# A change to a kernel

A Trainium2 kernel in raw Bass for eight cores. Each change is traced through the code before it is run; then its result is given, and at the end why.

## The reference

~~~python
import jax, jax.numpy as jnp
from jax import lax
import numpy as np
D_MODEL = 1024
BATCH = 8
SEQ = 4096
DEPTH = 2
D_MIX = D_MODEL
D_FOURIER = D_MIX // 2
F_GROUPS = 4
F_GROUP_DIM = D_FOURIER // F_GROUPS
D_GLA_V = D_MIX - D_FOURIER
GLA_HEADS = 4
DV_HEAD = D_GLA_V // GLA_HEADS
DK_HEAD = DV_HEAD // 2
D_GLA_K = GLA_HEADS * DK_HEAD
GATE_RANK = 16
GATE_LOGIT_NORMALIZER = 16.0
CHUNK = 64
D_FF = -(-8 * D_MODEL // (3 * 256)) * 256
EPS = 1e-6
IN_SIZES = (D_FOURIER, D_GLA_K, D_GLA_K, D_GLA_V, D_GLA_V, GATE_RANK, GATE_RANK)
IN_COLS = sum(IN_SIZES)
IN_OFFSETS = tuple(int(o) for o in np.cumsum(IN_SIZES)[:-1])
def rmsnorm(x, w):
    xf = x.astype(jnp.float32)
    y = xf * lax.rsqrt(jnp.mean(xf * xf, axis=-1, keepdims=True) + EPS)
    return (y * w.astype(jnp.float32)).astype(x.dtype)
def fourier_mix(u):
    b, s, _ = u.shape
    uf = u.astype(jnp.float32).reshape(b, s, F_GROUPS, F_GROUP_DIM)
    y = jnp.fft.fftn(uf, axes=(1, 3), norm="ortho").real
    return y.reshape(b, s, D_FOURIER).astype(u.dtype)
def gla_chunked(q, k, v, log_a):
    b, h, s, dk = q.shape
    dv = v.shape[-1]
    n = s // CHUNK
    q = q.reshape(b, h, n, CHUNK, dk)
    k = k.reshape(b, h, n, CHUNK, dk)
    v = v.reshape(b, h, n, CHUNK, dv)
    cum = jnp.cumsum(log_a.reshape(b, h, n, CHUNK, dk), axis=3)
    cum_last = cum[:, :, :, -1:, :]
    q_e = q * jnp.exp(cum)
    k_e = k * jnp.exp(-cum)
    k_end = k * jnp.exp(cum_last - cum)
    mask = jnp.tril(jnp.ones((CHUNK, CHUNK), dtype=bool))
    att = jnp.where(mask, jnp.einsum('bhnid,bhnjd->bhnij', q_e, k_e), 0.0)
    o_intra = jnp.einsum('bhnij,bhnjv->bhniv', att, v)
    chunk_state = jnp.einsum('bhnjd,bhnjv->bhndv', k_end, v)
    decay = jnp.exp(cum_last[:, :, :, 0, :])
    def step(state, inp):
        dec, cs = inp
        return state * dec[..., None] + cs, state
    init = jnp.zeros((b, h, dk, dv), q.dtype)
    _, prev = lax.scan(step, init, (jnp.moveaxis(decay, 2, 0), jnp.moveaxis(chunk_state, 2, 0)))
    prev = jnp.moveaxis(prev, 0, 2)
    o_inter = jnp.einsum('bhnid,bhndv->bhniv', q_e, prev)
    return (o_intra + o_inter).reshape(b, h, s, dv)
def gla_bidirectional(h_in, qp, kp, vp, gp, af, ab, w_af, b_af, w_ab, b_ab, w_onorm):
    b, s, _ = qp.shape
    dt = qp.dtype
    heads = lambda t, d: t.astype(jnp.float32).reshape(b, s, GLA_HEADS, d).transpose(0, 2, 1, 3)
    q = heads(qp, DK_HEAD) * (DK_HEAD ** -0.5)
    k = heads(kp, DK_HEAD)
    v = heads(vp, DV_HEAD)
    la_f = jax.nn.log_sigmoid((af @ w_af + b_af).astype(jnp.float32)) / GATE_LOGIT_NORMALIZER
    la_b = jax.nn.log_sigmoid((ab @ w_ab + b_ab).astype(jnp.float32)) / GATE_LOGIT_NORMALIZER
    la_f = heads(la_f, DK_HEAD)
    la_b = heads(la_b, DK_HEAD)
    o_fwd = gla_chunked(q, k, v, la_f)
    flip = lambda t: jnp.flip(t, axis=2)
    o_bwd = flip(gla_chunked(flip(q), flip(k), flip(v), flip(la_b)))
    o = (o_fwd + o_bwd).transpose(0, 2, 1, 3)
    o = rmsnorm(o, w_onorm)
    g = jax.nn.silu(gp.astype(jnp.float32)).reshape(b, s, GLA_HEADS, DV_HEAD)
    return (o * g).reshape(b, s, D_GLA_V).astype(dt)
def setup_inputs(seed: int = 0) -> dict:
    key = jax.random.key(seed)
    ks = jax.random.split(key, 16)
    nrm = lambda k, shape, scale: jax.random.normal(k, shape, jnp.float32) * scale
    gain = lambda k: 1.0 + 0.02 * jax.random.normal(k, (DEPTH, D_MODEL), jnp.float32)
    return {
        "x": jax.random.normal(ks[0], (BATCH, SEQ, D_MODEL), jnp.float32),
        "norm_mix_pre": gain(ks[1]),
        "w_in": nrm(ks[2], (DEPTH, D_MODEL, IN_COLS), D_MODEL ** -0.5),
        "w_alpha_fwd": nrm(ks[3], (DEPTH, GATE_RANK, D_GLA_K), GATE_RANK ** -0.5),
        "b_alpha_fwd": nrm(ks[4], (DEPTH, D_GLA_K), 0.1),
        "w_alpha_bwd": nrm(ks[5], (DEPTH, GATE_RANK, D_GLA_K), GATE_RANK ** -0.5),
        "b_alpha_bwd": nrm(ks[6], (DEPTH, D_GLA_K), 0.1),
        "gla_out_norm": 1.0 + 0.02 * jax.random.normal(ks[7], (DEPTH, DV_HEAD), jnp.float32),
        "w_out": nrm(ks[8], (DEPTH, D_MIX, D_MODEL), D_MIX ** -0.5),
        "norm_mix_post": gain(ks[9]),
        "norm_ffn_pre": gain(ks[10]),
        "w_ffn_gate": nrm(ks[11], (DEPTH, D_MODEL, D_FF), D_MODEL ** -0.5),
        "w_ffn_up": nrm(ks[12], (DEPTH, D_MODEL, D_FF), D_MODEL ** -0.5),
        "w_ffn_down": nrm(ks[13], (DEPTH, D_FF, D_MODEL), D_FF ** -0.5),
        "norm_ffn_post": gain(ks[14]),
    }
def reference(x, norm_mix_pre, w_in, w_alpha_fwd, b_alpha_fwd, w_alpha_bwd, b_alpha_bwd,
              gla_out_norm, w_out, norm_mix_post, norm_ffn_pre, w_ffn_gate, w_ffn_up,
              w_ffn_down, norm_ffn_post):
    for l in range(DEPTH):
        h = rmsnorm(x, norm_mix_pre[l])
        p = h @ w_in[l]
        fp, qp, kp, vp, gp, af, ab = jnp.split(p, IN_OFFSETS, axis=-1)
        y_f = fourier_mix(fp)
        y_g = gla_bidirectional(h, qp, kp, vp, gp, af, ab, w_alpha_fwd[l], b_alpha_fwd[l],
                                w_alpha_bwd[l], b_alpha_bwd[l], gla_out_norm[l])
        m = jnp.concatenate([y_f, y_g], axis=-1) @ w_out[l]
        x = x + rmsnorm(m, norm_mix_post[l])
        h2 = rmsnorm(x, norm_ffn_pre[l])
        f = (jax.nn.silu(h2 @ w_ffn_gate[l]) * (h2 @ w_ffn_up[l])) @ w_ffn_down[l]
        x = x + rmsnorm(f, norm_ffn_post[l])
    return x
~~~

## The kernel

This version passes the check below. Parts that the changes do not touch are left out, as marked.

~~~python
import numpy as np
import ml_dtypes
import concourse.bass as bass
import concourse.mybir as mybir
from concourse.bass_utils import run_bass_kernel_spmd
F32 = mybir.dt.float32
BF16 = mybir.dt.bfloat16
AF = mybir.ActivationFunctionType
ALU = mybir.AluOpType
S = 4096
D = 1024
NT = S // 128
DFF = 2816
NF = DFF // 128
INC = 2080
EPS = 1e-6
DEPTH = 2
NG = 2 * NT
ARENA_COLS = 52736
FOLD = [(0, 0), (0, 1), (1, 0), (1, 1), (2, 0), (2, 1), (3, 0), (3, 1)]
# ... lines 21 to 29 stand in the diff
        self.sem = nc.alloc_semaphore(name)
        self.table = {}
        self.plan = plan.get(name)
    def __call__(self, *key):
        self.n += self.step
        self.table[key] = self.n
# ... lines 36 to 41 left out
    def wait_ge(self, sig, *key):
        v = sig.at(*key)
        if self.met.get(sig.name, 0) < v:
            self.met[sig.name] = v
            self.e.wait_ge(sig.sem, v)
def emit(nc, plan):
    sigs = {}
    def sig(name, step=1):
        sigs[name] = Sig(nc, name, plan, step)
        return sigs[name]
    def dma_sigs(name, n):
        return [sig(name + str(i), 16) for i in range(n)]
# ... lines 54 to 63 left out
    w_out = dt_in("w_out", [DEPTH, D, D])
    norm_mix_post = dt_in("norm_mix_post", [DEPTH, D])
    norm_ffn_pre = dt_in("norm_ffn_pre", [DEPTH, D])
    w_gate = dt_in("w_ffn_gate", [DEPTH, D, DFF])
    w_up = dt_in("w_ffn_up", [DEPTH, D, DFF])
    w_down = dt_in("w_ffn_down", [DEPTH, DFF, D])
    norm_ffn_post = dt_in("norm_ffn_post", [DEPTH, D])
# ... lines 71 to 80 left out
    c_mask = dt_in("c_mask", [2, 128, 512])
# ... lines 82 to 88 stand in the diff
    k_d = scratch("k_d", [S, 256], BF16)
# ... lines 90 to 95 stand in the diff
    class Space:
        def __init__(self, lo, hi):
            self.p, self.hi = lo, hi
        def f32(self, cols, parts=128):
            a = self.p
            self.p += cols
            assert self.p <= self.hi, (self.p, self.hi)
            return arena[0:parts, a:a + cols]
        def bf16(self, cols, parts=128):
            a = self.p
            self.p += (cols + 1) // 2
            assert self.p <= self.hi, (self.p, self.hi)
            return arena[0:parts, a:self.p].bitcast(BF16)
        def ring(self, n, cols, dt=F32, parts=128):
            return [self.f32(cols, parts) if dt == F32 else self.bf16(cols, parts) for _ in range(n)]
    R1, R2, R3 = 1600, 17984, 26176
    sp = Space(0, R1)
    identb, onesb = sp.bf16(128), sp.bf16(128)
    nw = sp.f32(32)
    wpost = sp.f32(1024)
# ... lines 116 to 119 left out
    nwv = nw.rearrange("p (l k c) -> p l k c", l=2, k=2)
    sp = Space(R1, R2)
# ... lines 122 to 126 left out
    sp = Space(R2, ARENA_COLS)
# ... lines 128 to 143 left out
    YTs = arena[:, R2:R3].bitcast(BF16).rearrange("p (g s) -> p g s", g=4)
# ... lines 145 to 147 left out
    ygv = ygT.rearrange("p (h s) -> p h s", h=4)
    OTv = OT.rearrange("p (h s) -> p h s", h=4)
    sp = Space(R3, ARENA_COLS)
# ... lines 151 to 158 left out
    R_sg = sp.ring(3, 512, BF16)
    R_ex = sp.ring(2, 256)
    R_lap = sp.ring(3, 256, BF16)
    R_Ek = sp.ring(3, 256)
    R_ke = sp.ring(3, 256, BF16)
    R_EqT = sp.ring(5, 512, F32, 64)
    R_EkT = sp.ring(3, 512, F32, 64)
    R_qeT = sp.ring(6, 512, BF16, 64)
    R_keT = sp.ring(3, 512, BF16, 64)
    R_att = sp.ring(4, 512, BF16)
    R_prev = sp.ring(4, 512, BF16, 64)
    R_tmps = sp.ring(2, 512, F32, 64)
    R_osum = sp.ring(5, 512)
    R_sq = sp.ring(3, 512, BF16)
# ... lines 173 to 197 stand in the diff
        return psum[:, b0 * 512:(b0 + 2) * 512]
    def tok(n):
        return slice(n * 128, (n + 1) * 128)
    def ss_col(l, what, tl):
        c = l * 128 + {"a": 0, "d": 32, "e": 64, "f": 96}[what] + tl
# ... lines 203 to 209 left out
    s_hb = sig("dve_hb")
    s_phase = sig("phase_end")
    s_x = dma_sigs("x_in", 4)
    s_stage = dma_sigs("stage_in", 4)
    s_wact = sig("act_wcast")
    s_wdve = sig("dve_wcast")
# ... lines 216 to 221 left out
    s_tr = sig("pe_tr")
    s_hT = sig("act_hT")
    s_hTe = sig("dve_hT")
# ... lines 225 to 233 left out
    s_psF = sig("pe_wfold")
# ... lines 235 to 245 left out
    s_ex, s_lap, s_EqT, s_EkT, s_Ek = (sig("act_" + n) for n in ("ex", "lap", "EqT", "EkT", "Ek"))
# ... lines 247 to 262 stand in the diff
    s_u = sig("dve_u")
    s_down = sig("pe_down")
# ... lines 265 to 288 left out
    def x_of(l):
        return (x_in, xb_d) if l == 0 else (xb_d, y_out)
# ... lines 291 to 298 left out
    def pe_prog(e):
        w = Waits(e)
        def transposes(l, t, j):
            tp = bank[j % 2].bitcast(BF16)
# ... lines 303 to 317 left out
        for l in range(DEPTH):
            for j in range(4):
                transposes(l, 0, j)
            for t in range(8):
                u = t * 21
                hTv = a_hTv[t % 2]
# ... lines 324 to 335 left out
                if t == 0:
                    block(0)
                    w.wait_ge(s_mz, l)
                    def turn(c):
# ... lines 340 to 343 left out
                        tp = bank[c % 2].bitcast(BF16)
# ... lines 345 to 394 left out
            for u, (r, c, h) in enumerate(SEQ):
# ... lines 396 to 398 left out
                cs = slice(c * 128, (c + 1) * 128)
# ... lines 400 to 425 left out
            for s in range(-2, NG + 13):
# ... lines 427 to 466 left out
                if in_range(gi):
                    dr = gi // NT
# ... lines 469 to 473 left out
                    for h in range(4):
                        i = e.matmul(bank[2][0:64, tok(h)], lhsT=lap[:, h * 64:(h + 1) * 64], rhs=trd, start=True, stop=True)
                    i.then_inc(*s_pc(l, gi))
                gi = s
                if in_range(gi):
                    dr = gi // NT
                    w.wait_ge(s_laT[gi % 4], l, gi)
                    if gi >= 1:
# ... lines 482 to 560 stand in the diff
        def sumsq(l, what, tl, src, junk):
            col = ss_col(l, what, tl)
            e.activation(out=junk, in_=src, func=AF.Square, accum_out=col).then_inc(*s_sq(l, what, tl))
            w.wait_ge(s_sq, l, what, tl)
            e.activation(out=col, in_=col, func=AF.Sqrt, scale=1.0 / D, bias=EPS).then_inc(*s_rms(l, what, tl))
        w.wait_ge(s_ss0)
        w.wait_ge(s_const, 7)
        for l in range(DEPTH):
            def norm_a(t):
                for j in range(4):
                    w.wait_ge(s_x[j], l, t)
                    if t > 0:
                        w.wait_ge(s_tr, l, "a", t - 1, j)
                    sumsq(l, "a", t + 8 * j, a_xt[j], a_hb[j])
            def cast_in(bi):
                lo, hi = WBLK[bi]
                for kk, c in wblk_chunks(bi):
                    if kk % 2:
                        w.wait_ge(s_stage[kk % 4], l, "in", kk)
                        e.activation(out=winv[:, c, lo:hi], in_=a_stage[kk % 4][:, 0:hi - lo], func=AF.Copy, scale=nwv[:, l, 0, c:c + 1]).then_inc(*s_wact(l, "in", kk))
            def hT_a(t):
                for j in range(4):
                    w.wait_ge(s_tr, l, "a", t, j)
                    if t >= 2:
                        w.wait_ge(s_psA, l, (t - 2) * 21 + 20)
                    e.copy(out=a_hTv[t % 2][:, :, j * 128:(j + 1) * 128], in_=bank[j % 2].bitcast(BF16).rearrange("p (c t) -> p c t", c=8)).then_inc(*s_hT(l, t, j))
# ... lines 587 to 637 left out
            for s in range(-2, NG + 13):
# ... lines 639 to 648 left out
                if in_range(gi):
                    dr, n, tk = gi_of(gi)
                    if dr == 0:
                        w.wait_ge(s_po, l, gi)
                        e.copy(out=OTv[:, :, tk], in_=h4(bank[5 + gi % 2])).then_inc(*s_OT(l, gi))
# ... lines 654 to 659 left out
                if in_range(gi):
# ... lines 661 to 663 left out
                    e.copy(out=R_prev[(gi + 1) % 4], in_=state).then_inc(*s_prev(l, gi))
# ... lines 665 to 678 left out
                if in_range(gi):
# ... lines 680 to 682 left out
                    if gi >= 3:
# ... lines 684 to 746 stand in the diff
            col = ss_col(l, what, tl)
            w.wait_ge(s_rms, l, what, tl)
# ... lines 749 to 760 stand in the diff
                for j in range(4):
                    tl = t + 8 * j
                    col = rinv(l, "a", tl)
                    e.tensor_scalar(out=a_hb[j], in0=a_xt[j], scalar1=col, scalar2=None, op0=ALU.mult).then_inc(*s_hb(l, "a", tl))
            def cast_in(bi):
                lo, hi = WBLK[bi]
                for kk, c in wblk_chunks(bi):
                    if kk % 2 == 0:
                        w.wait_ge(s_stage[kk % 4], l, "in", kk)
                        e.tensor_scalar(out=winv[:, c, lo:hi], in0=a_stage[kk % 4][:, 0:hi - lo], scalar1=nwv[:, l, 0, c:c + 1], scalar2=None, op0=ALU.mult).then_inc(*s_wdve(l, "in", kk))
            def bfly(t, lo, hi):
# ... lines 772 to 774 left out
                B, N, A, R = slice(0, 252), slice(252, 256), slice(256, 512), slice(252, 512)
                add, sub = ALU.add, ALU.subtract
# ... lines 777 to 841 left out
            for s in range(-2, NG + 13):
                gi = s - 12
                if in_range(gi) and gi >= NT:
                    dr, n, tk = gi_of(gi)
                    t1 = R_t1[gi % 2]
# ... lines 847 to 850 left out
                    e.tensor_tensor(out=ygv[:, :, tk], in0=h4(t1), in1=h4(R_sg[gi % 3]), op=ALU.mult).then_inc(*s_yg(l, gi))
                gi = s - 9
                if in_range(gi) and gi >= NT:
# ... lines 854 to 858 left out
                    e.tensor_tensor(out=h4(R_osum[gi % 5]), in0=h4(bank[5 + gi % 2]), in1=OTv[:, :, tk], op=ALU.add).then_inc(*s_osum(l, gi))
                gi = s - 6
                if in_range(gi):
# ... lines 862 to 869 left out
                    e.tensor_tensor(out=tmps, in0=state, in1=bank[4][0:64, :], op=ALU.add).then_inc(*s_tmps(l, gi))
# ... lines 871 to 873 left out
                    e.tensor_tensor(out=att, in0=bank[3], in1=mask[:, dr * 512:(dr + 1) * 512], op=ALU.mult).then_inc(*s_att(l, gi))
# ... lines 875 to 878 left out
                    e.tensor_tensor(out=h4(state), in0=h4(tmps), in1=h4(EqT)[:, :, dcol:dcol + 1].to_broadcast([64, 4, 128]), op=ALU.mult).then_inc(*s_state(l, gi))
                gi = s - 4
                if in_range(gi):
                    w.wait_ge(s_EqT, l, gi)
                    w.wait_ge(s_lqk[gi % 4], l, gi, "kt")
                    if gi >= 6:
# ... lines 885 to 923 stand in the diff
                    w.wait_ge(s_up, l, n)
# ... lines 925 to 942 stand in the diff
        for l in range(DEPTH):
            e.memset(YB[:, :, 0, 252:256], 0.0)
# ... lines 945 to 950 stand in the diff
                    e.dma_start(out=qT_d[h].rearrange("d (j t p) -> d j t p", j=4, t=8)[:, :, t, :], in_=qsv[(h % 2) * 64:(h % 2) * 64 + 64, h // 2, :].rearrange("p (j q) -> p j q", j=4)).then_inc(*s_oq(l, t, h))
# ... lines 952 to 961 left out
                    e.dma_start(out=sgT_d[h].rearrange("d (j t p) -> d j t p", j=4, t=8)[:, :, t, :], in_=sgv[:, h, :].rearrange("p (j q) -> p j q", j=4)).then_inc(*s_osg(l, t, h))
# ... lines 963 to 968 stand in the diff
            phase_end(e, w, "pool", l, "B")
            e.dma_start(out=walpha[0:16, 0:256], in_=w_af[l]).then_inc(*s_wal(l, 0))
            e.dma_start(out=walpha[0:16, 256:512], in_=w_ab[l]).then_inc(*s_wal(l, 1))
# ... lines 972 to 977 stand in the diff
                        w.wait_ge(s_state, l, gi - 1)
# ... lines 979 to 983 left out
                if in_range(gi):
# ... lines 985 to 988 left out
                    e.tensor_tensor(out=R_keT[gi % 3], in0=R_kT[gi % 4], in1=R_EkT[gi % 3], op=ALU.mult).then_inc(*s_keT(l, gi))
                    w.wait_ge(s_Ek, l, gi)
                    if gi >= 3:
                        w.wait_ge(s_pk, l, gi - 3)
# ... lines 993 to 1009 stand in the diff
            e.dma_start(out=aT_d[a, 16:17, :], in_=c_ones[0:32, :].rearrange("(o a) b -> o (a b)", o=1)).then_inc(*s_ones(a))
        n = 0
        e.dma_start(out=identb, in_=c_ident).then_inc(*s_const(0))
# ... lines 1013 to 1015 left out
        for l in range(DEPTH):
            e.dma_start(out=nwv[:, l, 0, :], in_=norm_mix_pre[l].rearrange("(c p) -> p c", p=128), allow_slow_non_contiguous=True).then_inc(*s_const(2 + 3 * l))
            e.dma_start(out=nwv[:, l, 1, :], in_=norm_ffn_pre[l].rearrange("(c p) -> p c", p=128), allow_slow_non_contiguous=True).then_inc(*s_const(3 + 3 * l))
            e.dma_start(out=wonorm[:, l:l + 1], in_=gla_on[l].rearrange("(p o) -> p o", o=1), allow_slow_non_contiguous=True).then_inc(*s_const(4 + 3 * l))
        for l in range(DEPTH):
            x_src, x_fin = x_of(l)
            e.dma_start(out=mz, in_=c_mz).then_inc(*s_mz(l))
            def load_x(t):
                for j in range(4):
                    tl = t + 8 * j
                    if t > 0:
                        w.wait_ge(s_hb, l, "a", tl - 1)
                    e.dma_start(out=a_xt[j], in_=x_src[tok(tl), :]).then_inc(*s_x[j](l, t))
            def load_w(bi):
                lo, hi = WBLK[bi]
                for kk, c in wblk_chunks(bi):
                    if kk >= 4:
                        w.wait_ge(s_wact if kk % 2 else s_wdve, l, "in", kk - 4)
                    e.dma_start(out=a_stage[kk % 4][:, 0:hi - lo], in_=w_in[l, c * 128:(c + 1) * 128, lo:hi]).then_inc(*s_stage[kk % 4](l, "in", kk))
# ... lines 1035 to 1052 left out
            phase_end(e, w, "sp", l, "A")
            for h in range(2):
# ... lines 1055 to 1060 stand in the diff
                gi = s + 2
# ... lines 1062 to 1083 left out
                if in_range(gi) and gi >= NT:
                    dr, n, tk = gi_of(gi)
                    if gi - 3 >= NT:
# ... lines 1087 to 1145 stand in the diff
        block.vector(dve_prog)
        block.gpsimd(pool_prog)
        block.sync(sp_prog)
    return {n: s.table for n, s in sigs.items()}
# ... lines 1150 to 1154 left out
def _consts():
# ... lines 1156 to 1161 left out
    fw = np.zeros((128, 4, 512))
# ... lines 1163 to 1177 left out
    N = S
    nrm = 1.0 / np.sqrt(N * 128.0)
    c["c_alt"] = (np.where(i % 2, -nrm, nrm)[:, None] * np.ones((1, 2))).astype(np.float32).astype(bf)
    def waves(n, k):
        ph = 2 * np.pi * np.mod(np.arange(n, dtype=np.float64)[:, None] * k[None, :], N) / N
# ... lines 1183 to 1211 left out
~~~

## The check

Each version is built for the chip and then run in the instruction-level simulator with its race detector on. The run must end, and the outputs must be finite and agree with the reference within bounds. A version can fail by a data race, a semaphore race, a deadlock, NaN or inf, wrong values, a read of memory that it has not written, or a refusal by the build. The simulator fills memory that was never written with NaN and refuses most reads of bytes that still belong to an earlier tile.

## Change 1, to the kernel above

~~~diff
--- before.py
+++ after.py
@@ -21,9 +21,7 @@
 FOLD_G = [(0, 1, 2), (0, 1, 2, 3), (0, 1), (2, 3)]
 WORDER = [1, 0, 2, 3, 4]
 WBLK = [(0, 512), (512, 1024), (1024, 1536), (1536, 2048), (2048, 2080)]
-FBLK = [(0, 6), (6, 12), (12, 17), (17, 22)]
-FOF = [bi for bi, (a, b) in enumerate(FBLK) for _ in range(a, b)]
-PRE_G, PRE_U = (6, 7), (0, 1, 2)
+NP = NF // 2
 class Sig:
     def __init__(self, nc, name, plan, step=1):
         self.name, self.step, self.n = name, step, 0
@@ -82,7 +80,6 @@
     y_out = nc.dram_tensor("y", [S, D], F32, kind="ExternalOutput").ap()
     def scratch(name, shape, dt):
         return nc.dram_tensor(name, shape, dt, kind="Internal").ap()
-    xa_d = scratch("xa_d", [S, D], F32)
     xb_d = scratch("xb_d", [S, D], F32)
     qT_d = scratch("qT_d", [4, 64, S], BF16)
     kT_d = scratch("kT_d", [4, 64, S], BF16)
@@ -90,6 +87,8 @@
     v_d = scratch("v_d", [S, 512], BF16)
     sgT_d = scratch("sgT_d", [4, 128, S], BF16)
     aT_d = scratch("aT_d", [2, 17, S], BF16)
+    yt_d = scratch("yt_d", [4, 128, S], BF16)
+    gu_d = scratch("gu_d", [NP, 128, 2, 8, 256], BF16)
     arena = nc.alloc_sbuf_tensor("arena", [128, ARENA_COLS], F32)
     psum = nc.alloc_psum_tensor("psum", [128, 4096], F32)
     bank = [psum[:, b * 512:(b + 1) * 512] for b in range(8)]
@@ -173,25 +172,23 @@
     R_rstd = sp.ring(3, 512)
     R_t1 = sp.ring(2, 512)
     state = sp.f32(512, parts=64)
-    E_WG, E_WU, E_TR, E_WD = R1, R1 + 11264, R1 + 22528, 39488
-    wgv = arena[:, E_WG:E_WG + 11264].bitcast(BF16).rearrange("p (c n) -> p c n", c=8)
-    wuv = arena[:, E_WU:E_WU + 11264].bitcast(BF16).rearrange("p (c n) -> p c n", c=8)
-    wdv = arena[:, E_WD:E_WD + 11264].bitcast(BF16).rearrange("p (c n) -> p c n", c=NF)
-    sp = Space(R3, E_WD)
+    sp = Space(R1 + 8192, R2)
+    guv = [b.rearrange("p (u c n) -> p u c n", u=2, c=8) for b in sp.ring(3, 2 * 8 * 256, BF16)]
+    ytg = sp.bf16(4 * 512).rearrange("p (c s) -> p c s", c=4)
+    xs = [sp.f32(1024)]
+    sp = Space(R2, ARENA_COLS)
     woutv = sp.bf16(8 * 1024).rearrange("p (c n) -> p c n", c=8)
-    d_stage = sp.ring(4, 1024)
-    d_xt = sp.ring(3, 1024)
-    d_t1 = sp.ring(2, 1024)
-    fw = Space(E_WD + 11264, ARENA_COLS).bf16(4 * 512).rearrange("p (g c) -> p g c", g=4)
-    sp = Space(E_TR, E_WD)
+    fwt = sp.bf16(4 * 512)
+    fw = fwt.rearrange("p (g c) -> p g c", g=4)
+    wdv = sp.bf16(NF * 1024).rearrange("p (c n) -> p c n", c=NF)
     uTv = sp.bf16(NF * 512).rearrange("p (f t) -> p f t", f=NF)
     e_hTv = sp.bf16(8 * 512).rearrange("p (c t) -> p c t", c=8)
-    e_xn = sp.ring(2, 1024)
-    e_xr = sp.ring(2, 1024)
-    e_hb = sp.ring(4, 1024, BF16)
-    e_sg = sp.ring(2, 512, BF16)
-    e_t1 = sp.f32(1024)
-    e_stage = Space(E_WD + 11264, ARENA_COLS).ring(2, 768)
+    xs += sp.ring(6, 1024) + [fwt.bitcast(F32)]
+    r_t1 = sp.f32(1024)
+    r_hb = sp.ring(2, 1024, BF16)
+    r_sg = sp.ring(2, 512, BF16)
+    r_junk = sp.bf16(1024)
+    wpost_f = sp.f32(1024)
     def h4(ap):
         return ap.rearrange("p (h t) -> p h t", h=4)
     def pair(b0):
@@ -247,16 +244,18 @@
     s_prev, s_OT, s_osq, s_ln, s_rstd = (sig("act_" + n) for n in ("prev", "OT", "osq", "oln", "orstd"))
     s_qe, s_tmps, s_att, s_state, s_osum, s_t1, s_yg = (sig("dve_" + n) for n in ("qe", "tmps", "attm", "state", "osum", "t1", "yg"))
     s_keT, s_ke, s_st0, s_pv0 = (sig("pool_" + n) for n in ("keT", "ke", "state0", "prev0"))
-    s_wpost = sig("wpost_in", 16)
+    s_wpd, s_wpf = sig("wpost_mix_in", 16), sig("wpost_ffn_in", 16)
     s_wd = sig("wdown_in", 16)
-    s_wgu = sig("wgu_pre_in", 16)
-    s_xd = dma_sigs("xd_in", 3)
-    s_xo = dma_sigs("x_out", 3)
+    s_gc = sig("gu_cast", 16)
+    s_gu = dma_sigs("gu_in", 3)
+    s_yts = sig("spectrum_stored", 16)
+    s_ytg = sig("ytg_in", 16)
+    s_wo = sig("wout_in", 16)
+    s_xd = dma_sigs("xd_in", 8)
+    s_xo = dma_sigs("x_out", 8)
     s_psD = sig("pe_outproj")
     s_rt1 = sig("dve_resid_t1")
     s_rx = sig("dve_resid_x")
-    s_xn = dma_sigs("xn_in", 2)
-    s_xr = dma_sigs("xr_in", 2)
     s_gate = sig("pe_gate")
     s_up = sig("pe_up")
     s_silu = sig("act_silu")
@@ -482,79 +481,95 @@
                         w.wait_ge(s_ex, l, gi - 1)
                     e.matmul(bank[0][:, 0:256], lhsT=R_aT[gi % 4], rhs=walpha[:, dr * 256:(dr + 1) * 256], start=True, stop=True).then_inc(*s_pl(l, gi))
             phase_end(e, w, "pe", l, "C")
-            w.wait_ge(s_wact, l, "out", 3)
-            w.wait_ge(s_wdve, l, "out", 2)
+            w.wait_ge(s_wo, l, 7)
             w.wait_ge(s_fw, l)
             for u, (j, hf) in enumerate(FOLD):
                 gs = FOLD_G[j]
                 for g in gs:
                     i = e.matmul(bank[u], lhsT=fw[:, g, j * 128:(j + 1) * 128], rhs=woutv[:, g, hf * 512:(hf + 1) * 512], start=g == gs[0], stop=g == gs[-1])
                 i.then_inc(*s_psF(l, u))
-            w.wait_ge(s_wact, l, "out", 7)
-            w.wait_ge(s_wdve, l, "out", 6)
             w.wait_ge(s_wp_act, l, 6)
             w.wait_ge(s_wp_dve, l, 7)
-            for tl in range(NT):
-                b0 = (tl % 3) * 2
-                if tl >= 3:
-                    w.wait_ge(s_rt1, l, "d", tl - 3)
+            def outproj(g, j):
+                tl = g * 4 + j
+                if j >= 2:
+                    w.wait_ge(s_rt1, l, "d", tl - 2)
+                elif g > 0:
+                    w.wait_ge(s_u, l, (g - 1) * NF + 20 + j)
+                w.wait_ge(s_ytg, l, g)
                 for hf in range(2):
                     hs = slice(hf * 512, (hf + 1) * 512)
                     for c in range(8):
-                        src = ygv[:, c - 4, tok(tl)] if c >= 4 else YTs[:, c, tok(tl)]
-                        i = e.matmul(bank[b0 + hf], lhsT=src, rhs=woutv[:, c, hs], start=c == 0, stop=c == 7)
+                        src = ygv[:, c - 4, tok(tl)] if c >= 4 else ytg[:, c, tok(j)]
+                        i = e.matmul(bank[(j % 2) * 2 + hf], lhsT=src, rhs=woutv[:, c, hs], start=c == 0, stop=c == 7)
                 i.then_inc(*s_psD(l, tl))
-            phase_end(e, w, "pe", l, "D")
-            def tr_e(g):
-                tp = bank[7].bitcast(BF16)
-                for j in range(4):
-                    w.wait_ge(s_hb, l, "e", g * 4 + j)
-                    if j > 0:
-                        w.wait_ge(s_hTe, l, g, j - 1)
-                    elif g > 1:
-                        w.wait_ge(s_rt1, l, "f", (g - 1) * 4 - 1)
-                    for c in range(8):
-                        i = e.transpose(out=tp[:, c * 128:(c + 1) * 128], in_=e_hb[j][:, c * 128:(c + 1) * 128], identity=identb)
-                    i.then_inc(*s_tr(l, "e", g, j))
-            tr_e(0)
-            w.wait_ge(s_wgu, l, 4)
-            w.wait_ge(s_wd, l, NF - 1)
+            def turn_h(g, j):
+                tl = g * 4 + j
+                b = (4, 5, 0, 2)[j]
+                tp = bank[b].bitcast(BF16)
+                if j >= 2:
+                    w.wait_ge(s_rt1, l, "d", tl)
+                elif g > 0:
+                    w.wait_ge(s_rt1, l, "f", tl - 4 - j)
+                w.wait_ge(s_hb, l, "e", tl)
+                for c in range(8):
+                    i = e.transpose(out=tp[:, c * 128:(c + 1) * 128], in_=r_hb[j % 2][:, c * 128:(c + 1) * 128], identity=identb)
+                i.then_inc(*s_tr(l, "e", g, j))
+            def down(g, j):
+                tl = g * 4 + j
+                b0 = 4 + (j % 2) * 2
+                if tl >= 2:
+                    w.wait_ge(s_rt1, l, "f", tl - 2)
+                if j == 2 and g + 1 < 8:
+                    w.wait_ge(s_hTe, l, g + 1, 1)
+                for hf in range(2):
+                    for f in range(NF):
+                        i = e.matmul(bank[b0 + hf], lhsT=uTv[:, f, j * 128:(j + 1) * 128], rhs=wdv[:, f, hf * 512:(hf + 1) * 512], start=f == 0, stop=f == NF - 1)
+                i.then_inc(*s_down(l, tl))
+            for j in range(4):
+                outproj(0, j)
+            for j in range(4):
+                turn_h(0, j)
             for g in range(8):
                 w.wait_ge(s_hTe, l, g, 3)
                 for f in range(NF):
-                    if g == 0:
-                        w.wait_ge(s_wact, l, "ffn", FOF[f])
-                        w.wait_ge(s_wdve, l, "ffn", FOF[f])
                     pg, pu = bank[(f % 2) * 2], bank[1 + (f % 2) * 2]
                     n = g * NF + f
-                    if n >= 2:
+                    pr = g * NP + f // 2
+                    wv, fs = guv[pr % 3], slice((f % 2) * 128, (f % 2) * 128 + 128)
+                    w.wait_ge(s_gu[pr % 3], l, pr)
+                    if f >= 2:
                         w.wait_ge(s_silu, l, n - 2)
                     for c in range(8):
-                        i = e.matmul(pg, lhsT=wgv[:, c, f * 128:(f + 1) * 128], rhs=e_hTv[:, c, :], start=c == 0, stop=c == 7)
+                        i = e.matmul(pg, lhsT=wv[:, 0, c, fs], rhs=e_hTv[:, c, :], start=c == 0, stop=c == 7)
                     i.then_inc(*s_gate(l, n))
-                    if n >= 2:
+                    if f >= 2:
                         w.wait_ge(s_u, l, n - 2)
                     for c in range(8):
-                        i = e.matmul(pu, lhsT=wuv[:, c, f * 128:(f + 1) * 128], rhs=e_hTv[:, c, :], start=c == 0, stop=c == 7)
+                        i = e.matmul(pu, lhsT=wv[:, 1, c, fs], rhs=e_hTv[:, c, :], start=c == 0, stop=c == 7)
                     i.then_inc(*s_up(l, n))
-                if g + 1 < 8:
-                    tr_e(g + 1)
+                nxt = g + 1 < 8
+                if nxt:
+                    outproj(g + 1, 0)
+                    outproj(g + 1, 1)
                 w.wait_ge(s_u, l, g * NF + NF - 1)
-                for j in range(4):
-                    tl = g * 4 + j
-                    b0 = 4 + (tl % 2) * 2
-                    if tl >= 2:
-                        w.wait_ge(s_rt1, l, "f", tl - 2)
-                    if j == 1 and g + 1 < 8:
-                        w.wait_ge(s_hTe, l, g + 1, 3)
-                    for hf in range(2):
-                        for f in range(NF):
-                            i = e.matmul(bank[b0 + hf], lhsT=uTv[:, f, j * 128:(j + 1) * 128], rhs=wdv[:, f, hf * 512:(hf + 1) * 512], start=f == 0, stop=f == NF - 1)
-                    i.then_inc(*s_down(l, tl))
-            phase_end(e, w, "pe", l, "E")
+                w.wait_ge(s_wd, l, NF - 1)
+                down(g, 0)
+                if nxt:
+                    outproj(g + 1, 2)
+                    outproj(g + 1, 3)
+                    turn_h(g + 1, 0)
+                    turn_h(g + 1, 1)
+                down(g, 1)
+                down(g, 2)
+                if nxt:
+                    turn_h(g + 1, 2)
+                    turn_h(g + 1, 3)
+                down(g, 3)
+            phase_end(e, w, "pe", l, "D")
     def phase_end(e, w, who, l, ph):
         e.drain().then_inc(*s_phase(l, ph, who))
-        n = (l * 5 + "ABCDE".index(ph) + 1) * 5
+        n = (l * 4 + "ABCD".index(ph) + 1) * 5
         e.wait_ge(s_phase.sem, n)
     def act_prog(e):
         w = Waits(e)
@@ -684,63 +699,50 @@
                         w.wait_ge(s_pc, l, gi - 3)
                     e.activation(out=R_lap[gi % 3], in_=R_ex[gi % 2], func=AF.Ln, bias=1.0, scale=1.0).then_inc(*s_lap(l, gi))
             phase_end(e, w, "act", l, "C")
-            for c in range(1, 8, 2):
-                w.wait_ge(s_stage[c % 4], l, "out", c)
-                e.copy(out=woutv[:, c, :], in_=d_stage[c % 4]).then_inc(*s_wact(l, "out", c))
             w.wait_ge(s_psF, l, 7)
             for u in range(0, 8, 2):
                 j, hf = FOLD[u]
                 e.copy(out=woutv[:, j, hf * 512:(hf + 1) * 512], in_=bank[u]).then_inc(*s_wp_act(l, u))
-            for tl in range(NT):
+            def sq_mix(g, j):
+                tl = g * 4 + j
                 w.wait_ge(s_psD, l, tl)
-                if tl >= 2:
-                    w.wait_ge(s_rx, l, "d", tl - 2)
-                sumsq(l, "d", tl, pair((tl % 3) * 2), d_t1[tl % 2])
-            phase_end(e, w, "act", l, "D")
-            def cast_ffn(bi):
-                fa, fb = FBLK[bi]
-                for kk, wv, c in ffn_chunks(bi):
-                    if kk % 2:
-                        w.wait_ge(s_stage[kk % 2], l, "ffn", kk)
-                        i = e.copy(out=wv[:, c, fa * 128:fb * 128], in_=e_stage[kk % 2][:, 0:(fb - fa) * 128])
-                        i.then_inc(*s_wact(l, "fk", kk))
-                s_wact.table[(l, "ffn", bi)] = s_wact.n
-            def norm_e(g, j):
+                sumsq(l, "d", tl, pair((j % 2) * 2), r_junk)
+            def sq_x(g, j):
                 tl = g * 4 + j
-                w.wait_ge(s_xn[tl % 2], l, tl)
-                if g > 0:
-                    w.wait_ge(s_tr, l, "e", g - 1, j)
-                sumsq(l, "e", tl, e_xn[tl % 2], e_hb[j])
-            cast_ffn(0)
+                w.wait_ge(s_rx, l, "d", tl)
+                sumsq(l, "e", tl, xs[tl % 8], r_junk)
+            def sq_down(g, j):
+                tl = g * 4 + j
+                w.wait_ge(s_down, l, tl)
+                sumsq(l, "f", tl, pair(4 + (j % 2) * 2), r_junk)
             for j in range(4):
-                norm_e(0, j)
+                sq_mix(0, j)
+                if j:
+                    sq_x(0, j - 1)
+            sq_x(0, 3)
             for g in range(8):
                 for f in range(NF):
                     n = g * NF + f
                     w.wait_ge(s_gate, l, n)
                     if n >= 2:
                         w.wait_ge(s_u, l, n - 2)
-                    e.activation(out=e_sg[f % 2], in_=bank[(f % 2) * 2], func=AF.Silu).then_inc(*s_silu(l, n))
-                    if g == 0 and f in (0, 5, 11):
-                        cast_ffn({0: 1, 5: 2, 11: 3}[f])
-                    if g + 1 < 8 and f in (3, 8, 13, 18):
-                        norm_e(g + 1, (f - 3) // 5)
-                for j in range(4):
-                    tl = g * 4 + j
-                    w.wait_ge(s_down, l, tl)
-                    if tl >= 1:
-                        w.wait_ge(s_rx, l, "f", tl - 1)
-                    sumsq(l, "f", tl, pair(4 + (tl % 2) * 2), e_t1)
-            phase_end(e, w, "act", l, "E")
-    def ffn_chunks(bi):
-        n = 0
-        for b in range(4):
-            for wv, skip in ((wgv, PRE_G), (wuv, PRE_U)):
-                for c in range(8):
-                    if c not in skip:
-                        if b == bi:
-                            yield n, wv, c
-                        n += 1
+                    e.activation(out=r_sg[f % 2], in_=bank[(f % 2) * 2], func=AF.Silu).then_inc(*s_silu(l, n))
+                nxt = g + 1 < 8
+                if nxt:
+                    sq_mix(g + 1, 0)
+                    sq_mix(g + 1, 1)
+                    sq_x(g + 1, 0)
+                    sq_x(g + 1, 1)
+                sq_down(g, 0)
+                if nxt:
+                    sq_mix(g + 1, 2)
+                    sq_mix(g + 1, 3)
+                    sq_x(g + 1, 2)
+                    sq_x(g + 1, 3)
+                sq_down(g, 1)
+                sq_down(g, 2)
+                sq_down(g, 3)
+            phase_end(e, w, "act", l, "D")
     def dve_prog(e):
         w = Waits(e)
         def rinv(l, what, tl):
@@ -749,12 +751,11 @@
             e.reciprocal(out=col, in_=col).then_inc(*s_rinv(l, what, tl))
             w.wait_ge(s_rinv, l, what, tl)
             return col
-        def resid(l, what, tl, m, xt, t1):
+        def resid(l, what, tl, m, wp):
             col = rinv(l, what, tl)
-            w.wait_ge(s_wpost, l, what)
-            e.scalar_tensor_tensor(out=t1, in0=m, scalar=col, in1=wpost, op0=ALU.mult, op1=ALU.mult).then_inc(*s_rt1(l, what, tl))
+            e.scalar_tensor_tensor(out=r_t1, in0=m, scalar=col, in1=wp, op0=ALU.mult, op1=ALU.mult).then_inc(*s_rt1(l, what, tl))
             w.wait_ge(s_rt1, l, what, tl)
-            return e.tensor_tensor(out=xt, in0=xt, in1=t1, op=ALU.add).then_inc(*s_rx(l, what, tl))
+            e.tensor_tensor(out=xs[tl % 8], in0=xs[tl % 8], in1=r_t1, op=ALU.add).then_inc(*s_rx(l, what, tl))
         w.wait_ge(s_const, 7)
         for l in range(DEPTH):
             def norm_a(t):
@@ -885,39 +886,42 @@
                         w.wait_ge(s_po, l, gi - 6)
                     e.tensor_tensor(out=R_qeT[gi % 6], in0=R_qT[gi % 4], in1=R_EqT[gi % 5], op=ALU.mult).then_inc(*s_qe(l, gi))
             phase_end(e, w, "dve", l, "C")
-            for c in range(0, 8, 2):
-                w.wait_ge(s_stage[c % 4], l, "out", c)
-                e.tensor_copy(out=woutv[:, c, :], in_=d_stage[c % 4]).then_inc(*s_wdve(l, "out", c))
             w.wait_ge(s_psF, l, 7)
             for u in range(1, 8, 2):
                 j, hf = FOLD[u]
                 e.tensor_copy(out=woutv[:, j, hf * 512:(hf + 1) * 512], in_=bank[u]).then_inc(*s_wp_dve(l, u))
-            for tl in range(NT):
-                w.wait_ge(s_xd[tl % 3], l, tl)
-                resid(l, "d", tl, pair((tl % 3) * 2), d_xt[tl % 3], d_t1[tl % 2])
-            phase_end(e, w, "dve", l, "D")
-            def cast_ffn(bi):
-                fa, fb = FBLK[bi]
-                for kk, wv, c in ffn_chunks(bi):
-                    if kk % 2 == 0:
-                        w.wait_ge(s_stage[kk % 2], l, "ffn", kk)
-                        e.tensor_copy(out=wv[:, c, fa * 128:fb * 128], in_=e_stage[kk % 2][:, 0:(fb - fa) * 128]).then_inc(*s_wdve(l, "fk", kk))
-                s_wdve.table[(l, "ffn", bi)] = s_wdve.n
-            def norm_e(g, j):
+            w.wait_ge(s_wpd, l)
+            w.wait_ge(s_wpf, l)
+            def add_mix(g, j):
+                tl = g * 4 + j
+                w.wait_ge(s_xd[tl % 8], l, tl)
+                resid(l, "d", tl, pair((j % 2) * 2), wpost)
+            def norm_x(g, j):
                 tl = g * 4 + j
                 col = rinv(l, "e", tl)
-                e.tensor_scalar(out=e_hb[j], in0=e_xn[tl % 2], scalar1=col, scalar2=None, op0=ALU.mult).then_inc(*s_hb(l, "e", tl))
-            def hT_e(g):
-                for j in range(4):
-                    w.wait_ge(s_tr, l, "e", g, j)
-                    if g > 0:
-                        w.wait_ge(s_up, l, (g - 1) * NF + NF - 1)
-                    e.tensor_tensor(out=e_hTv[:, :, j * 128:(j + 1) * 128], in0=bank[7].bitcast(BF16).rearrange("p (c t) -> p c t", c=8),
-                                    in1=nwv[:, l, 1, :].unsqueeze(2).to_broadcast([128, 8, 128]), op=ALU.mult).then_inc(*s_hTe(l, g, j))
-            cast_ffn(0)
-            for j in range(4):
-                norm_e(0, j)
-            hT_e(0)
+                if tl >= 2:
+                    w.wait_ge(s_tr, l, "e", (tl - 2) // 4, (tl - 2) % 4)
+                e.tensor_scalar(out=r_hb[j % 2], in0=xs[tl % 8], scalar1=col, scalar2=None, op0=ALU.mult).then_inc(*s_hb(l, "e", tl))
+            def put_h(g, j):
+                w.wait_ge(s_tr, l, "e", g, j)
+                if g > 0:
+                    w.wait_ge(s_up, l, (g - 1) * NF + NF - 1)
+                e.tensor_tensor(out=e_hTv[:, :, j * 128:(j + 1) * 128], in0=bank[(4, 5, 0, 2)[j]].bitcast(BF16).rearrange("p (c t) -> p c t", c=8),
+                                in1=nwv[:, l, 1, :].unsqueeze(2).to_broadcast([128, 8, 128]), op=ALU.mult).then_inc(*s_hTe(l, g, j))
+            def add_down(g, j):
+                resid(l, "f", g * 4 + j, pair(4 + (j % 2) * 2), wpost_f)
+            add_mix(0, 0)
+            add_mix(0, 1)
+            norm_x(0, 0)
+            add_mix(0, 2)
+            norm_x(0, 1)
+            put_h(0, 0)
+            add_mix(0, 3)
+            put_h(0, 1)
+            norm_x(0, 2)
+            norm_x(0, 3)
+            put_h(0, 2)
+            put_h(0, 3)
             for g in range(8):
                 for f in range(NF):
                     n = g * NF + f
@@ -925,18 +929,28 @@
                     w.wait_ge(s_silu, l, n)
                     if g > 0:
                         w.wait_ge(s_down, l, g * 4 - 1)
-                    e.tensor_tensor(out=uTv[:, f, :], in0=bank[1 + (f % 2) * 2], in1=e_sg[f % 2], op=ALU.mult).then_inc(*s_u(l, n))
-                    if g == 0 and f in (0, 5, 11):
-                        cast_ffn({0: 1, 5: 2, 11: 3}[f])
-                    if g + 1 < 8 and f in (3, 8, 13, 18):
-                        norm_e(g + 1, (f - 3) // 5)
-                if g + 1 < 8:
-                    hT_e(g + 1)
-                for j in range(4):
-                    tl = g * 4 + j
-                    w.wait_ge(s_xr[tl % 2], l, tl)
-                    resid(l, "f", tl, pair(4 + (tl % 2) * 2), e_xr[tl % 2], e_t1)
-            phase_end(e, w, "dve", l, "E")
+                    e.tensor_tensor(out=uTv[:, f, :], in0=bank[1 + (f % 2) * 2], in1=r_sg[f % 2], op=ALU.mult).then_inc(*s_u(l, n))
+                nxt = g + 1 < 8
+                if nxt:
+                    add_mix(g + 1, 0)
+                    add_mix(g + 1, 1)
+                    norm_x(g + 1, 0)
+                    norm_x(g + 1, 1)
+                add_down(g, 0)
+                if nxt:
+                    add_mix(g + 1, 2)
+                    add_mix(g + 1, 3)
+                    put_h(g + 1, 0)
+                    put_h(g + 1, 1)
+                    norm_x(g + 1, 2)
+                    norm_x(g + 1, 3)
+                add_down(g, 1)
+                if nxt:
+                    put_h(g + 1, 2)
+                    put_h(g + 1, 3)
+                add_down(g, 2)
+                add_down(g, 3)
+            phase_end(e, w, "dve", l, "D")
     def pool_prog(e):
         w = Waits(e)
         e.memset(ss_all, 0.0).then_inc(*s_ss0())
@@ -945,6 +959,8 @@
             e.memset(y0n, 0.0).then_inc(*s_yb0(l))
             for t in range(8):
                 u = t * 21
+                for n, src in enumerate((w_gate, w_up)):
+                    e.dma_start(out=gu_d[:, :, n, t, :].rearrange("f p n -> p f n"), in_=src[l, t * 128:(t + 1) * 128, :].rearrange("p (f n) -> p f n", f=NP)).then_inc(*s_gc(l, t, n))
                 w.wait_ge(s_pA_dve, l, u)
                 w.wait_ge(s_pA_act, l, u + 1)
                 for h in range(4):
@@ -963,6 +979,7 @@
                 w.wait_ge(s_pA_dve, l, u + 20)
                 for a in range(2):
                     e.dma_start(out=aT_d[a, 0:16, :].rearrange("r (j t p) -> r j t p", j=4, t=8)[:, :, t, :], in_=ast[a * 16:(a + 1) * 16, :].rearrange("p (j q) -> p j q", j=4)).then_inc(*s_oa(l, t, a))
+            w.wait_ge(s_gc, l, 7, 1)
             for sg, key in ((s_oq, (l, 7, 3)), (s_ok, (l, 7, 3)), (s_okt, (l, 7)), (s_ov, (l, 7)), (s_osg, (l, 7, 3)), (s_oa, (l, 7, 1))):
                 w.wait_ge(sg, *key)
             phase_end(e, w, "pool", l, "A")
@@ -972,6 +989,10 @@
             e.dma_start(out=walpha[16:17, 0:256], in_=b_af[l:l + 1, :]).then_inc(*s_wal(l, 2))
             e.dma_start(out=walpha[16:17, 256:512], in_=b_ab[l:l + 1, :]).then_inc(*s_wal(l, 3))
             for s in range(-2, NG + 13):
+                if s == 12:
+                    w.wait_ge(s_yts, l, 3)
+                    for c in range(8):
+                        e.dma_start(out=woutv[:, c, :], in_=w_out[l, c * 128:(c + 1) * 128, :]).then_inc(*s_wo(l, c))
                 gi = s - 6
                 if in_range(gi) and gi % NT == 0:
                     if gi > 0:
@@ -993,17 +1014,32 @@
                     e.tensor_tensor(out=R_ke[gi % 3], in0=R_kt[gi % 4], in1=R_Ek[gi % 3], op=ALU.mult).then_inc(*s_ke(l, gi))
             w.wait_ge(s_wal, l, 3)
             phase_end(e, w, "pool", l, "C")
+            x_src, x_fin = x_of(l)
+            def load_group(g):
+                if g > 0:
+                    w.wait_ge(s_psD, l, g * 4 - 1)
+                e.dma_start(out=ytg, in_=yt_d[:, :, g * 512:(g + 1) * 512].rearrange("c p s -> p c s")).then_inc(*s_ytg(l, g))
+                for j in range(4):
+                    tl = g * 4 + j
+                    if tl >= 8:
+                        w.wait_ge(s_xo[tl % 8], l, tl - 8)
+                    if tl == 7:
+                        w.wait_ge(s_psF, l, 7)
+                    e.dma_start(out=xs[tl % 8], in_=x_src[tok(tl), :]).then_inc(*s_xd[tl % 8](l, tl))
+            load_group(0)
             for c in range(NF):
                 e.dma_start(out=wdv[:, c, :], in_=w_down[l, c * 128:(c + 1) * 128, :]).then_inc(*s_wd(l, c))
-            n = 0
-            for wv, src, cs in ((wgv, w_gate, PRE_G), (wuv, w_up, PRE_U)):
-                for c in cs:
-                    e.dma_start(out=wv[:, c, :], in_=src[l, c * 128:(c + 1) * 128, :]).then_inc(*s_wgu(l, n))
-                    n += 1
+            for g in range(8):
+                if g + 1 < 8:
+                    load_group(g + 1)
+                for j in range(4):
+                    tl = g * 4 + j
+                    w.wait_ge(s_rx, l, "f", tl)
+                    e.dma_start(out=x_fin[tok(tl), :], in_=xs[tl % 8]).then_inc(*s_xo[tl % 8](l, tl))
+            for tl in range(NT - 8, NT):
+                w.wait_ge(s_xo[tl % 8], l, tl)
             w.wait_ge(s_wd, l, NF - 1)
-            w.wait_ge(s_wgu, l, 4)
             phase_end(e, w, "pool", l, "D")
-            phase_end(e, w, "pool", l, "E")
     def sp_prog(e):
         w = Waits(e)
         for a in range(2):
@@ -1055,6 +1091,8 @@
                 for ab in range(2):
                     e.dma_start(out=m1v[ab][:, :, h * 512:(h + 1) * 512], in_=c_dft1[ab, :, h * 512:(h + 1) * 512].rearrange("(t p) k -> p t k", p=128)).then_inc(*s_m1[h](l, ab))
             phase_end(e, w, "sp", l, "B")
+            for c in range(4):
+                e.dma_start(out=yt_d[c], in_=YTs[:, c, :]).then_inc(*s_yts(l, c))
             e.dma_start(out=tri.rearrange("p (a t) -> p a t", a=2), in_=c_tri.rearrange("a p t -> p a t")).then_inc(*s_cC(l, 0))
             e.dma_start(out=mask.rearrange("p (a t) -> p a t", a=2), in_=c_mask.rearrange("a p t -> p a t")).then_inc(*s_cC(l, 1))
             for s in range(-2, NG + 13):
@@ -1087,59 +1125,15 @@
                         w.wait_ge(s_yg, l, gi - 3)
                     e.dma_start(out=h4(R_sg[gi % 3]), in_=sgT_d[:, :, tk].rearrange("h d t -> d h t")).then_inc(*s_lsg[gi % 3](l, gi))
             phase_end(e, w, "sp", l, "C")
-            e.dma_start(out=wpost, in_=norm_mix_post[l:l + 1, :].to_broadcast([128, 1024])).then_inc(*s_wpost(l, "d"))
             e.dma_start(out=fw, in_=c_fw).then_inc(*s_fw(l))
-            for c in range(8):
-                if c >= 4:
-                    w.wait_ge(s_wact if c % 2 else s_wdve, l, "out", c - 4)
-                e.dma_start(out=d_stage[c % 4], in_=w_out[l, c * 128:(c + 1) * 128, :]).then_inc(*s_stage[c % 4](l, "out", c))
-            def load_xd(tl):
-                if tl >= 3:
-                    w.wait_ge(s_xo[tl % 3], l, "d", tl - 3)
-                e.dma_start(out=d_xt[tl % 3], in_=x_src[tok(tl), :]).then_inc(*s_xd[tl % 3](l, tl))
-            load_xd(0)
-            load_xd(1)
-            for tl in range(NT):
-                w.wait_ge(s_rx, l, "d", tl)
-                e.dma_start(out=xa_d[tok(tl), :], in_=d_xt[tl % 3]).then_inc(*s_xo[tl % 3](l, "d", tl))
-                if tl + 2 < NT:
-                    load_xd(tl + 2)
-            for tl in range(NT - 3, NT):
-                w.wait_ge(s_xo[tl % 3], l, "d", tl)
+            e.dma_start(out=wpost, in_=norm_mix_post[l:l + 1, :].to_broadcast([128, 1024])).then_inc(*s_wpd(l))
+            e.dma_start(out=wpost_f, in_=norm_ffn_post[l:l + 1, :].to_broadcast([128, 1024])).then_inc(*s_wpf(l))
+            w.wait_ge(s_gc, l, 7, 1)
+            for pr in range(8 * NP):
+                if pr >= 3:
+                    w.wait_ge(s_up, l, (pr - 3) * 2 + 1)
+                e.dma_start(out=guv[pr % 3], in_=gu_d[pr % NP]).then_inc(*s_gu[pr % 3](l, pr))
             phase_end(e, w, "sp", l, "D")
-            e.dma_start(out=wpost, in_=norm_ffn_post[l:l + 1, :].to_broadcast([128, 1024])).then_inc(*s_wpost(l, "f"))
-            def load_ffn(bi):
-                fa, fb = FBLK[bi]
-                for kk, wv, c in ffn_chunks(bi):
-                    if kk >= 2:
-                        w.wait_ge(s_wact if kk % 2 else s_wdve, l, "fk", kk - 2)
-                    src = w_gate if kk in GATE_KK else w_up
-                    e.dma_start(out=e_stage[kk % 2][:, 0:(fb - fa) * 128], in_=src[l, c * 128:(c + 1) * 128, fa * 128:fb * 128]).then_inc(*s_stage[kk % 2](l, "ffn", kk))
-            def load_xn(g, j):
-                tl = g * 4 + j
-                if tl >= 2:
-                    w.wait_ge(s_hb, l, "e", tl - 2)
-                e.dma_start(out=e_xn[tl % 2], in_=xa_d[tok(tl), :]).then_inc(*s_xn[tl % 2](l, tl))
-            load_ffn(0)
-            for j in range(4):
-                load_xn(0, j)
-            for g in range(8):
-                for f in range(NF):
-                    if g == 0 and f in (0, 5, 11):
-                        load_ffn({0: 1, 5: 2, 11: 3}[f])
-                    if g + 1 < 8 and f in (3, 8, 13, 18):
-                        load_xn(g + 1, (f - 3) // 5)
-                for j in range(4):
-                    tl = g * 4 + j
-                    if tl >= 2:
-                        w.wait_ge(s_xo[tl % 2], l, "f", tl - 2)
-                    e.dma_start(out=e_xr[tl % 2], in_=xa_d[tok(tl), :]).then_inc(*s_xr[tl % 2](l, tl))
-                    w.wait_ge(s_rx, l, "f", tl)
-                    e.dma_start(out=x_fin[tok(tl), :], in_=e_xr[tl % 2]).then_inc(*s_xo[tl % 2](l, "f", tl))
-            for tl in range(NT - 2, NT):
-                w.wait_ge(s_xo[tl % 2], l, "f", tl)
-            phase_end(e, w, "sp", l, "E")
-    GATE_KK = {b * 11 + i for b in range(4) for i in range(8 - len(PRE_G))}
     with nc.Block() as block:
         block.tensor(pe_prog)
         block.scalar(act_prog)
~~~

### Trace

1. Hunks in order.
 - Constants: `FBLK`, `FOF`, `PRE_*` go; `NP = 11` comes in.
 - DRAM: `xa_d` goes; `yt_d` [4,128,4096] and `gu_d` [11,128,2,8,256] in bf16 are new.
 - Arena: phases D and E merge. `guv` (3 slots), `ytg` and `xs[0]` sit at R1+8192. `woutv`, `fwt`, `wdv`, `uTv`, `e_hTv`, `xs[1..7]`, `r_*` and `wpost_f` sit from R2.
 - Signals: `s_wpd/wpf`, `s_gc`, `s_gu`×3, `s_yts`, `s_ytg`, `s_wo`, `s_xd`×8 and `s_xo`×8.
 - PE: new `outproj`, `turn_h`, `down`. `phase_end` counts four phases.
 - ACT: `sq_mix`, `sq_x`, `sq_down`. DVE: `add_mix`, `norm_x`, `put_h`, `add_down`.
 - Pool: casts to `gu_d` in phase A, loads `woutv` at s == 12 of C, loads and stores x in D.
 - SP: stores YTs, streams `guv`.

2. Space. From R1+8192: 3·2048 + 1024 + 1024 = 8192 columns, ending exactly at R2 = 17984. From R2: 4096 + 1024 + 11264 + 5632 + 2048 + 6144 + 1024 + 1024 + 512 + 512 + 1024 = 34304 columns, or 137216 bytes, against 34752 columns, or 139008 bytes. It fits. `xs` has 1 + 6 + 1 = 8 entries. The placement of `ygT` is left out. At 8192 columns it fits below R1+8192, and the bound R1+8192 is consistent with that.

3. Does `woutv`, written during phase C, hit live data? It covers 17984 to 22080, inside YTs (17984 to 26176); the phase C `Space` starts at R3. YTs is read by the four stores `yt_d[c]`. Pool waits `w.wait_ge(s_yts, l, 3)`, which is 64 counts per layer. With four DMAs of 16 each on that signal, the value needs every one to have landed in full. The same wait orders Pool's later reads of `yt_d`.

4. Does the gate/up stream carry the right weights? The destination `gu_d[:, :, n, t, :]` becomes [128,11,256] and the source "p (f n)" is [128,11,256]. The load `gu_d[pr % NP]` is [128,2,8,256], equal to `guv`. For g=3, f=7: pr = 36, pr%11 = 3, and columns 128..255 of that block are columns 896..1023, tile 7. The cast is on the Pool queue, where the Trainium skill's DMA page places casting. Pool waits `s_gc` (l,7,1), the total of 16 DMAs, before ending A, and layer 1 overwrites only after the barrier of layer 0's D.

5. Slot reuse of `guv`: pr ≥ 3 waits `s_up(l, (pr-3)*2+1)`, the second tile of the pair that held the slot. For pr=3 that is n=1; for the last, pr=87, it is n=169, pair 84, slot 0. PE waited on that slot's signal before those matmuls, so one DMA at a time is in flight per `s_gu[i]`.

6. PSUM banks 0–3. `outproj(0,0..1)` follow `s_wp_act` and `s_wp_dve`, which cover the fold's reads. `outproj(.,2..3)` wait `s_rt1 "d"` of tl-2. `turn_h(.,2)` writes bank 0 after `s_rt1(l,"d",tl)`, which ends the reads of pair 0; ACT's square read is earlier through `s_rms`. Could the f < 2 gate matmuls, now with no `s_silu` wait, overwrite live banks? Banks 0 and 2 were last read by `put_h(g,2)` and `put_h(g,3)`, and banks 1 and 3 by `add_mix(g,2)` and `add_mix(g,3)`. All precede `s_hTe(l,g,3)` on DVE, which PE awaits. `outproj(g+1,0)` waits `s_u` of f=20, and j=1 waits f=21, so banks 0/1 and 2/3 have been read by both engines.

7. Banks 4–7. `turn_h(g+1,0)` and `turn_h(g+1,1)` use banks 4 and 5; both wait `s_rt1 "f"` at tl-4-j = 4g, the reader of `down(g,0)`. `down(g,2)` waits that same value and `s_hTe(l,g+1,1)`, after both transposes are read. `down(g,0)` waits "f" 4g-2; `down(g,1)` waits 4g-1 and `down(g,3)` waits 4g+1 for pair 6. For g=0 the fold and `s_hTe(l,0,3)` cover banks 4 and 5, and the fold waits cover 6 and 7.

8. Can the interleaved queues lock? Prelude: PE runs outproj 0 and 1; ACT squares 0 and 1, then x 0. DVE runs add 0, add 1, norm 0, add 2. PE's outproj 2 needs only rt1 d 0. DVE's put 0 follows norm 1 and needs PE's turn 0, which follows outproj 3 (rt1 d 1). Norm 2 needs turn 0 and norm 3 needs turn 1. Every requirement lies earlier.

9. Middle trip, g=3. PE: out 16, 17, down 12, out 18, 19, turns 16, 17, down 13, 14, turns 18, 19, down 15. DVE: add 16, 17, norms 16, 17, add_down 12, add 18, 19, put 16, 17, norms 18, 19, add_down 13, put 18, 19, add_down 14, 15. Turn 16 needs rt1 f 12, available. Put 16 needs turn 16, whose needs precede it. Add_down 13 needs down 13, which needs rt1 f 11. Down 14 needs put 17, which is earlier. Put 18 needs turn 18 after down 14. Down 15 needs rt1 f 13, before put 18. ACT's order matches and nothing closes a cycle. At g=7 only the four downs remain, and the `g + 1 < 8` guard drops the absent `s_hTe`.

10. Pool in D: `load_group(g+1)` waits `s_psD(4g+3)`, already met without later Pool work, then `s_xo` of tl-8. At g=1, tl=8 waits store 0, issued at g=0 after `s_rx "f" 0`. That `s_rx` follows ACT's and DVE's reads of the slot. `xs[7]` shares bytes with `fw`; the load of tl=7 waits `s_psF(l,7)`, after the fold's last read.

11. Small buffers. `r_hb`: `norm_x` waits the transpose of tl-2. `e_hTv`: `put_h` waits `s_up` of the previous group's f=21. `uTv`: waits `s_down(l, 4g-1)`. `r_t1` is single: does the next multiply overwrite it while the add reads? Between them `rinv` issues a reciprocal and waits for its own increment; VectorE's queue is strict FIFO by the Trainium skill's PSUM page, so the add is done. `r_junk` is ordered by the `s_sq` wait in `sumsq`.

12. First reads and removed waits. `wpost` and `wpost_f` are awaited by `s_wpd` and `s_wpf`. `woutv` is read after `s_wo` 7 and `wdv` after `s_wd` 21, both full totals. Without `xa_d`, x stays in `xs` from `add_mix` to `add_down`. Layer 1 reads `xb_d` after the last eight `s_xo` waits and the barrier. Every printed engine ends A to D, matching `l * 4`.

13. Forecast: nothing found fails. The riskiest access is `woutv` written over YTs during phase C, closed by `w.wait_ge(s_yts, l, 3)`; next is PE's reuse of banks 4 and 5, closed by `s_hTe(l, g+1, 1)`. The doubt left is in the unprinted layout of `ygT`. The version should pass.

Verdict before the run: it passes the check (chance of passing: 84 in 100).

### Result

The version passed the check. It also gave the right result on a Trainium2 chip.

## Why change 1 passed

A near version produced NaN or inf:

~~~text
NonfiniteError: arena has 73 nan elements, 0.11138916015625%
~~~

From that version to this one:

~~~diff
--- before.py
+++ after.py
@@ -183,5 +183,5 @@
     wdv = sp.bf16(NF * 1024).rearrange("p (c n) -> p c n", c=NF)
     uTv = sp.bf16(NF * 512).rearrange("p (f t) -> p f t", f=NF)
-    hTv = sp.bf16(8 * 512).rearrange("p (c t) -> p c t", c=8)
+    e_hTv = sp.bf16(8 * 512).rearrange("p (c t) -> p c t", c=8)
     xs += sp.ring(6, 1024) + [fwt.bitcast(F32)]
     r_t1 = sp.f32(1024)
@@ -542,10 +542,10 @@
                         w.wait_ge(s_silu, l, n - 2)
                     for c in range(8):
-                        i = e.matmul(pg, lhsT=wv[:, 0, c, fs], rhs=hTv[:, c, :], start=c == 0, stop=c == 7)
+                        i = e.matmul(pg, lhsT=wv[:, 0, c, fs], rhs=e_hTv[:, c, :], start=c == 0, stop=c == 7)
                     i.then_inc(*s_gate(l, n))
                     if f >= 2:
                         w.wait_ge(s_u, l, n - 2)
                     for c in range(8):
-                        i = e.matmul(pu, lhsT=wv[:, 1, c, fs], rhs=hTv[:, c, :], start=c == 0, stop=c == 7)
+                        i = e.matmul(pu, lhsT=wv[:, 1, c, fs], rhs=e_hTv[:, c, :], start=c == 0, stop=c == 7)
                     i.then_inc(*s_up(l, n))
                 nxt = g + 1 < 8
@@ -907,5 +907,5 @@
                 if g > 0:
                     w.wait_ge(s_up, l, (g - 1) * NF + NF - 1)
-                e.tensor_tensor(out=hTv[:, :, j * 128:(j + 1) * 128], in0=bank[(4, 5, 0, 2)[j]].bitcast(BF16).rearrange("p (c t) -> p c t", c=8),
+                e.tensor_tensor(out=e_hTv[:, :, j * 128:(j + 1) * 128], in0=bank[(4, 5, 0, 2)[j]].bitcast(BF16).rearrange("p (c t) -> p c t", c=8),
                                 in1=nwv[:, l, 1, :].unsqueeze(2).to_broadcast([128, 8, 128]), op=ALU.mult).then_inc(*s_hTe(l, g, j))
             def add_down(g, j):
~~~

The easiest break was the name of the transposed-activation tile, which DVE fills and PE reads. `pe_prog` contains `hTv = a_hTv[t % 2]` in its phase A loop. By Python scoping, `hTv` is therefore local throughout that function, and after t = 7 it is bound to `a_hTv[1]`, which no printed line changes.

In the near version the phase D tile was also called `hTv`. DVE's `put_h` would write the new tile, likely through the enclosing name (part of `dve_prog` is not printed). PE's gate and up matmuls took the phase A view instead. No semaphore can mend that: `s_hTe` ordered PE after writes to different bytes.

The message fits. 73 NaN at 0.11138916015625% makes 65536 elements, which is 128 × 512, the shape of `hTv[:, c, :]`. So the flagged access is likely the moving operand of a gate matmul: arena bytes that `put_h` did not fill, read as bf16. Other operands, such as the `woutv` and `wdv` slices, have that shape too, so the count alone does not single it out; the renamed lines do. Which bytes is not shown, since the placement of `a_hTv` is left out.

This version keeps it right with `rhs=e_hTv[:, c, :]` in both matmuls and `out=e_hTv[...]` in `put_h`, a name that no printed line of the engine programs rebinds. The deciding rule comes from the code. The near version on a chip: not run.

The trace in hindsight. The forecast was right. The space sums (8192 and 34304 columns), the pair and tile indices, the bank waits and the middle trip all recount as stated.

No single step decided it; steps 3 to 11 together closed the new reuse and the queue order. Steps 11 and 12 checked when `e_hTv` is rewritten and the first reads of the weights, but not which object that name denotes on PE, beside the local `hTv`. That was the near version's fault.

Steps 2 and 13 rested on the left-out layout of `ygT`; the pass settles that nothing there clashes in this run. Step 12's phase count also leans partly on unprinted `phase_end` calls.

To carry over. When a change renames or adds a buffer view shared by several engine functions, check in each function whether an earlier assignment makes that name local, since the writer and the reader may then address different bytes under one name.
